# A change to a kernel

A Trainium2 kernel in raw Bass. Each change is traced through the code before it is run; then its result is given, and at the end why.

## The inputs

From the reference program:

~~~python
D_MODEL = 1024
BATCH = 1
SEQ = 512
DEPTH = 1
DEC_BATCH = 1
DEC_SEQ = 512
PAST_LEN = 128
GRID_W = 64
QBLK = 128
D_PLE = 256
EPS = 1e-6
H_A = 4
DH_A = 64
W_A = H_A * 2 * DH_A
H_B = 8
KV_B = 2
REP_B = H_B // KV_B
DH_B = 64
W_B = H_B * DH_B
ROPE_THETA = 10000.0
H_C = 8
DH_C = 64
W_C = H_C * DH_C
NA_ROWS = 8
NA_COLS = 16
T5_BUCKETS = 32
T5_MAX_DIST = 128
IN_SIZES = (
    2 * H_A * DH_A, 2 * H_A * DH_A, W_A, W_A,
    W_B, KV_B * DH_B, KV_B * DH_B, W_B,
    W_C, W_C, W_C, W_C,
    3 * D_MODEL,
)
IN_W = sum(IN_SIZES)
kernel_name = "hybrid_diff_gqa_natten_encoder"
_drawn_inputs = setup_inputs
def setup_inputs(seed: int = 0) -> dict:
    key = jax.random.key(seed)
    ks = jax.random.split(key, 20)
    f32 = jnp.float32
    def nrm(k, shape, scale):
        return jax.random.normal(k, shape, f32) * scale
    return {
        "x_prompt": nrm(ks[0], (BATCH, SEQ, D_MODEL), 1.0),
        "x_sample": nrm(ks[1], (DEC_BATCH, DEC_SEQ, D_MODEL), 1.0),
        "p_prompt": nrm(ks[2], (DEPTH, BATCH, SEQ, D_PLE), 1.0),
        "p_sample": nrm(ks[3], (DEPTH, DEC_BATCH, DEC_SEQ, D_PLE), 1.0),
        "t5_table": nrm(ks[4], (T5_BUCKETS, 2 * H_A), 0.2),
        "pre_norm_g": 1.0 + nrm(ks[5], (DEPTH, D_MODEL), 0.1),
        "w_in": nrm(ks[6], (DEPTH, D_MODEL, IN_W), D_MODEL ** -0.5),
        "lambda_qk": nrm(ks[7], (DEPTH, 4, DH_A), 0.1),
        "subln_g": 1.0 + nrm(ks[8], (DEPTH, 2 * DH_A), 0.1),
        "q_norm_g": 1.0 + nrm(ks[9], (DEPTH, DH_B), 0.1),
        "k_norm_g": 1.0 + nrm(ks[10], (DEPTH, DH_B), 0.1),
        "na_rpb": nrm(ks[11], (DEPTH, H_C, 2 * NA_ROWS - 1, 2 * NA_COLS - 1), 0.2),
        "w_branch_a": nrm(ks[12], (DEPTH, W_A, D_MODEL), W_A ** -0.5),
        "w_branch_b": nrm(ks[13], (DEPTH, W_B, D_MODEL), W_B ** -0.5),
        "w_branch_c": nrm(ks[14], (DEPTH, W_C, D_MODEL), W_C ** -0.5),
        "w_out": nrm(ks[15], (DEPTH, D_MODEL, D_MODEL), D_MODEL ** -0.5),
        "post_norm_g": 1.0 + nrm(ks[16], (DEPTH, D_MODEL), 0.1),
        "w_ple_proj": nrm(ks[17], (DEPTH, D_PLE, D_MODEL), D_PLE ** -0.5),
        "w_ple_gate": nrm(ks[18], (DEPTH, D_MODEL, D_MODEL), D_MODEL ** -0.5),
    }
def setup_inputs(seed=0):
    import zlib
    import numpy as np
    out = dict(_drawn_inputs(seed))
    spreads = {}
    factors = {'q_norm_g': 8.0, 'k_norm_g': 8.0, 'na_rpb': 3.795}
    for name, (base, spread) in spreads.items():
        noise = np.random.default_rng([zlib.crc32(name.encode()), seed]).standard_normal(out[name].shape)
        drawn = base * np.exp(spread * noise) if base else spread * noise
        out[name] = __import__('jax').numpy.asarray(drawn.astype(out[name].dtype))
    for name, factor in factors.items():
        out[name] = (out[name] * factor).astype(out[name].dtype)
    return out
~~~

## The kernel

This version passes the check below. Parts that the changes do not touch are left out, as marked.

~~~python
import concourse.bass as bass
from concourse import mybir
from contextlib import ExitStack
F32 = mybir.dt.float32
F32R = mybir.dt.float32r
ALU = mybir.AluOpType
ACT = mybir.ActivationFunctionType
AX = mybir.AxisListType
P = 128
D = 1024
KC = D // P
TOK = 1024
TILES = TOK // P
GROUPS = 2
SEQ = TOK // GROUPS
QT = SEQ // P
GRID_W = 64
ROWS = SEQ // GRID_W
CB = P // ROWS
HD = 64
UNITS = 4
D_PLE = 256
T5 = 32
REL = 2 * SEQ - 1
ZW = 16 * 6 + 64 * 7 + 16
WIN = (ROWS - 1) * GRID_W + 48
NBIAS = 7 * P
# ... lines 28 to 31 left out
LEAD = 8
# ... lines 33 to 35 left out
C_KEYS = [(0, 2), (0, 3), (1, 4), (2, 4)]
C_BIAS = [0, 2 * P, 2 * P, 5 * P]
N_A = 0
N_KQV = 16
N_MERGE = [19, 42, 74]
# ... lines 41 to 49 stand in the diff
    with ExitStack() as ctx:
        def sb(name, shape, dt=F32):
            return ctx.enter_context(nc.sbuf_tensor(name, shape, dt))
        def sem(name):
            return ctx.enter_context(nc.semaphore(name))
        h_hi = sb("h_hi", [P, KC, TOK], F32R)
        h_lo = sb("h_lo", [P, KC, TOK], F32R)
# ... lines 57 to 64 left out
        vg = sb("vg", [P, TOK])
# ... lines 66 to 68 left out
        tables = sb("tables", [P, 2 * NBIAS + ZW])
        w_hi = sb("w_hi", [P, 2, TOK], F32R)
        w_lo = sb("w_lo", [P, 2, TOK], F32R)
        stage = sb("stage", [P, 2, TOK])
# ... lines 73 to 76 left out
        ps = ctx.enter_context(nc.psum_tensor("ps", [P, 8, 512], F32))
        bias = tables[:, 0:2 * NBIAS].rearrange("p (e n) -> p e n", e=2)
# ... lines 79 to 84 stand in the diff
        ones2 = small[:, 4:6]
        lam_sum = small[:, 6:8]
        lam_exp = small[:, 8:10]
        x_ss = small[:, 16:24]
        x_rstd = small[:, 24:32]
# ... lines 90 to 92 left out
        const_in = sem("const_in")
        x_in = [sem(f"x_in{i}") for i in range(4)]
        lam_summed = sem("lambda_summed")
        lam_exped = sem("lambda_exp")
        ones_ready = sem("ones_ready")
        f_turned = sem("t5_bias_in_psum")
        f_saved = sem("t5_bias_in_sbuf")
        f_stored = sem("t5_bias_in_dram")
        raw_in = sem("raw_bias_in")
        raw_used = sem("raw_bias_spread")
        bias_ready = sem("bias_ready")
        w_in_slot = [sem("stage0_in"), sem("stage1_in")]
        w_hi_done = sem("w_hi_done")
        w_ready = sem("w_split")
        block_done = sem("block_done")
        x_sq = sem("x_squared")
        x_var = sem("x_variance")
        x_pow = sem("x_rstd_ready")
        x_scaled = sem("x_scaled")
        x_turned = sem("x_turned")
        h_hi_done = sem("h_hi_done")
        h_ready = sem("h_split")
        q_hi_done = sem("q_hi_done")
        q_ready = sem("q_split")
        k_hi_done = sem("k_hi_done")
        k_ready = sem("k_split")
        plain = sem("plain_saved")
        turned = sem("plain_turned")
        v_hi_done = sem("v_hi_done")
        v_ready = sem("v_split")
# ... lines 123 to 132 left out
        maxed = sem("max_ready")
# ... lines 134 to 144 left out
        y_ready = sem("y_written")
# ... lines 146 to 153 left out
        y_split = sem("y_split")
        mg_tanh = sem("merge_tanh_done")
        merged = sem("merged")
# ... lines 157 to 159 left out
        pool_entered = sem("gpsimd_entered")
        g_in = sem("post_gain_in")
# ... lines 162 to 167 stand in the diff
        r_pow = sem("out_rstd")
        x2_ready = sem("x2_ready")
        x2_copied = sem("x2_copied")
        x2_turned = sem("x2_turned")
# ... lines 172 to 181 left out
        banks = lambda b: ps[:, b:b + 2, :].rearrange("p b n -> p (b n)")
        flat = lambda t: t[:, :, :].rearrange("p a n -> p (a n)")
        x_row = lambda t: m[:, t, :, :].rearrange("p k q -> p (k q)")
        y_row = lambda i: y[:, bass.ds(i, 1), :].rearrange("p a n -> p (a n)")
        s_row = lambda slot: s[:, slot, :, :].rearrange("p e n -> p (e n)")
        m_tile = lambda t: m[:, bass.ds(t, 1), :, :].rearrange("p t k q -> p (t k q)")
        flat4 = lambda t: t[:, :, :, :].rearrange("p a b n -> p (a b n)")
        y_hi, y_lo = flat4(pt_hi), flat4(pt_lo)
        lhs = [(q_hi, q_lo), (k_hi, k_lo)]
        pg_parts = [(y_hi, y_lo), (h_hi[:, 0:4, :].rearrange("p a n -> p (a n)"), h_lo[:, 0:4, :].rearrange("p a n -> p (a n)"))]
        p_hi, p_lo = flat(v_hi), flat(v_lo)
# ... lines 193 to 198 stand in the diff
        RAW_ROW = [2 * NBIAS + ZW, P]
        def skewed(base, first, dims):
            return bass.AP(tensor=base.tensor, offset=base.offset + first, ap=dims)
# ... lines 202 to 205 left out
        def turned_probs(pt, j, near, both):
            g, qt = divmod(j, QT)
            lo, hi = C_KEYS[qt] if near else (0, QT)
            cols = slice(qt * P, (qt + 1) * P)
# ... lines 210 to 220 left out
            def loop(self, i, per):
                self.start, self.per = self.base + self.n, per
                self.base, self.n = self.start + i * per, 0
            def leave(self, iterations):
                assert self.n == self.per, (self.n, self.per)
                self.base, self.n = self.start + iterations * self.per, 0
        block = ctx.enter_context(nc.Block())
        @block.sync
        def _(sp):
            def load_w(n, slot, src):
                sp.wait_ge(w_ready, LEAD + n - 1)
                sp.dma_start(stage[:, slot, 0:src.shape[-1]], src).then_inc(w_in_slot[slot], 16)
            def one(blocks, i):
                return blocks[bass.ds(i, 1)].rearrange("a p n -> (a p) n")
# ... lines 235 to 244 left out
            def load_rope(gain, swapped):
                sp.dma_start(rope_tab[:, 0:512], rope_cos).then_inc(rope_in, 16)
                sp.dma_start(rope_tab[:, 512:1024], rope_sin).then_inc(rope_in, 16)
                sp.dma_start(rope_tab[:, 1024:1152], gain.broadcast_to([P, P])).then_inc(rope_in, 16)
                sp.dma_start(rope_tab[:, 1152:1280], swapped.broadcast_to([P, P])).then_inc(rope_in, 16)
# ... lines 250 to 279 stand in the diff
                load_w(N_MERGE[0] + f, (N_MERGE[0] + f) % 2, w_gates[f])
            sp.wait_ge(roped, LEAD + 1)
            load_rope(q_g, q_g_swapped)
            load_merge_rest(0)
            with sp.Fori(0, UNITS - 1) as i:
# ... lines 285 to 289 left out
            with sp.Fori(0, UNITS) as i:
                for slot in range(4):
                    load_w(N_C + 4 * i + slot, slot % 2, one(w_qkvg_c, 4 * i + slot))
                    if slot % 2 == 1:
                        half = slot // 2
                        sp.wait_ge(rope_turned, LEAD + UNITS + 1)
                        sp.wait_ge(raw_used, LEAD + 8 + 2 * i + half)
                        row = rpb[bass.ds(2 * i + half, 1), :]
                        sp.dma_start(raw[:, 0:WIN], skewed(row, 0, [[GRID_W, ROWS], [1, CB], [1, WIN]])) \
# ... lines 299 to 308 stand in the diff
            sp.dma_start(p_raw, p_feat).then_inc(p_in, 16)
            for c in range(2):
                load_w(N_PG[0] + c, c, w_pg[c])
            with sp.Fori(1, TILES // 2) as i:
                for c in range(2):
                    load_w(N_PG[0] + 2 * i + c, c, one(w_pg, 2 * i + c))
                    sp.wait_ge(x2_ready, LEAD + 2 * i + c - 1)
                    sp.dma_start(y[:, c, :], one(x_tok, 2 * i + c)).then_inc(xr_in[c], 16)
# ... lines 317 to 336 left out
        def _(pool):
            steps = Steps(pool_step)
            def inv_sqrt(dst, src, signal):
                n = src.shape[-1]
                nc.gpsimd.tensor_tensor(dst, src, neg_half.broadcast_to([P, n]), ALU.pow).then_inc(signal, 1)
# ... lines 342 to 349 stand in the diff
                hi = w_hi[:, slot, 0:width] if hi is None else hi
                nc.gpsimd.tensor_tensor(dst, stage[:, slot, 0:width], f32(hi), ALU.subtract).then_inc(w_ready, 1)
            def split_merge(b, chunks):
                n, slot = N_MERGE[b], N_MERGE[b] % 2
                with pool.Fori(chunks.start, chunks.stop) as f:
# ... lines 355 to 357 left out
            with pool.Fori(0, UNITS) as i:
                split_w(N_A + 4 * i + 1, 1)
                pool.wait_ge(maxed, LEAD + 8 * i)
                for part in range(2):
                    pool.wait_ge(raw_in, 32 * i + 16 * part + 16)
# ... lines 363 to 400 left out
            with pool.Fori(0, UNITS) as i:
                split_w(N_C + 4 * i + 1, 1)
                pool.wait_ge(maxed, LEAD + 8 * (2 * UNITS + i))
                for half in range(2):
                    pool.wait_ge(raw_in, 16 * 8 + 32 * i + 16 * half + 16)
                    first = 0
                    for kind, (t0, nt) in enumerate([(1, 2), (0, 3), (0, 2)]):
                        last = nc.gpsimd.tensor_tensor(
# ... lines 409 to 413 left out
                    last.then_inc(raw_used, 1)
                    pool.wait_ge(raw_used, LEAD + 8 + 2 * i + half + 1)
                pool.sem_inc(bias_ready, 1)
                for k in range(2, 5):
                    split_w(N_C + 4 * i + k, k % 2)
            split_w(N_MERGE[2] + 1, 1)
# ... lines 420 to 435 stand in the diff
                    split_w(N_PG[1] + 2 * i + c, c, dst=pg_parts[1][1][:, cols], width=512,
                            hi=pg_parts[1][0][:, cols])
        @block.tensor
        def _(pe):
            mm = nc.tensor.matmul
            for signal in (f_turned, x_turned, block_done, turned, rope_turned, scores, p_turned, mixed,
                           ss_done, spread, r_done, x2_turned, pe_done):
                pe.sem_inc(signal, LEAD)
# ... lines 444 to 450 left out
            def project(n, slot, bank, chunks=range(KC)):
                if 0 in chunks:
                    pe.wait_ge(w_ready, LEAD + n + 1)
                for k in chunks:
                    done = project_part(slot, bank, k, k == 0, k == KC - 1)
                if KC - 1 in chunks:
                    done.then_inc(block_done, 1)
            def turn(src, bank, signal):
                for t in range(TILES):
                    done = nc.tensor.transpose(banks(bank)[:, t * P:(t + 1) * P], src[:, t * P:(t + 1) * P],
                                               ident[:, :])
                done.then_inc(signal, 1)
# ... lines 463 to 559 left out
            def merge_branch(b, f, n, slot):
                pe.wait_ge(merged, LEAD + b * KC + f)
                pe.wait_ge(w_ready, LEAD + n + 1)
                for c in range(UNITS):
                    if isinstance(f, int) and f == 0:
                        pe.wait_ge(y_split, LEAD + UNITS * b + c + 1)
# ... lines 566 to 570 left out
                done.then_inc(block_done, 1)
            def merge_rest(b):
# ... lines 573 to 576 left out
                with pe.Fori(1, KC // 2 - 1) as j:
                    for c in range(2):
                        f = 2 * j + c
                        merge_branch(b, f, n + 2 + 4 * j + 2 * c, slot)
# ... lines 581 to 600 stand in the diff
                n = N_A + 4 * i
                attend_qkv(i, i, n, False, False, GATE_SHARES_A, i, i, squares_taken)
                finish(i, False, False, lambda chunks: project(n + 4, 0, 4, chunks), lambda: project(n + 5, 1, 6))
# ... lines 604 to 609 left out
            pe.wait_ge(w_ready, LEAD + N_KQV + 2)
# ... lines 611 to 697 left out
            pe.wait_ge(merged, LEAD + 2 * KC)
# ... lines 699 to 707 left out
            finish(u, True, True, lambda chunks: project(N_MERGE[2], 0, 4, chunks), lambda: None)
            project(N_MERGE[2] + 1, 1, 6)
# ... lines 710 to 732 stand in the diff
                pe.wait_ge(x2_split, LEAD + t + 1)
                pe.wait_ge(o_ready, LEAD + t - 1)
                for k in range(KC):
                    for part, (a, w) in enumerate([(a_hi, g_hi), (a_hi, g_lo), (a_lo, g_hi)]):
# ... lines 737 to 750 stand in the diff
                with pe.Fori(0, TILES // 2 - 1) as i:
# ... lines 752 to 758 left out
                    turn_x2(last + 2, 0)
# ... lines 760 to 766 stand in the diff
            def split_w(n, slot, uses, dst=None, width=TOK):
                act.wait_ge(w_in_slot[slot], 16 * uses)
                if dst is None:
                    act.wait_ge(block_done, LEAD + n - 1)
                    dst = w_hi[:, slot, 0:width]
                nc.scalar.copy(dst, stage[:, slot, 0:width]).then_inc(w_hi_done, 1)
            def to_hi(dst, bank, scale, signal):
                nc.scalar.activation(dst, banks(bank), ACT.Copy, scale=scale).then_inc(signal, 1)
            def exp_probs(u, t, near, both):
                qt = t % QT
                lo, hi = C_KEYS[qt] if near else (0, QT)
                act.wait_ge(maxed, LEAD + 8 * u + t + 1)
                if both and not near:
                    act.wait_ge(p_turned, LEAD + 8 * u + t - 1)
                for e in range(2):
                    dst = s[:, t % 2, e, 0:(hi - lo) * P]
# ... lines 783 to 877 left out
            def merge_tanh(b, f, n, c):
                act.wait_ge(block_done, LEAD + n + 1)
                act.wait_ge(merged, LEAD + b * KC + f - 1)
                nc.scalar.activation(s_row(c), banks(4 + 2 * c), ACT.Tanh, scale=0.5).then_inc(mg_tanh, 1)
            def merge(b, split_out=None):
                n, slot = N_MERGE[b], N_MERGE[b] % 2
                uses = lambda k: (n + k) // 2 + 1
                def chunk(j, c):
                    k = 2 * c
                    split_w(n + 3 + k + 4 * j, 1 - slot, uses(3 + k) + 2 * j)
                    merge_tanh(b, 2 * j + c + 1, n + 1 + k + 4 * j, 1 - c)
                    split_w(n + 4 + k + 4 * j, slot, uses(4 + k) + 2 * j, width=512)
                for c in range(2):
                    chunk(0, c)
                with act.Fori(1, KC // 2 - 1) as j:
                    for c in range(2):
                        chunk(j, c)
                split_w(n + 15, 1 - slot, uses(15), width=512)
                merge_tanh(b, 7, n + 13, 1)
            act.wait_ge(f_turned, LEAD + 1)
# ... lines 898 to 913 stand in the diff
                attend_qkv(i, n, uses, False, False, 8, i + 1)
# ... lines 915 to 983 left out
            split_w(N_MERGE[2] + 2, 0, N_MERGE[2] // 2 + 2, width=512)
            merge_tanh(2, 0, N_MERGE[2], 0)
            for c in range(UNITS):
# ... lines 987 to 994 stand in the diff
                nc.scalar.activation(lhs[c][0][:, :], m_tile(2 * i + c), ACT.Copy, scale=0.5) \
                    .then_inc(mt_hi_done, 1)
            def out_tile(i, c, last):
                if c == 0:
                    m_hi(i, 1)
                elif not last:
# ... lines 1001 to 1022 stand in the diff
                nc.scalar.copy(p_hi[:, c * 256:(c + 1) * 256], p_raw[:, bass.ds((2 * i + c) * 256, 256)]) \
                    .then_inc(p_hi_done, 1)
            def embed(half, i, c, follow, copy):
# ... lines 1026 to 1030 left out
                if half == 0:
                    split_w(N_PG[1] + 2 * i + c, c, N_PG[1] // 2 + i + 1,
                            dst=pg_parts[1][0][:, bass.ds((2 * i + c) * 512, 512)], width=512)
                act.wait_ge(pe_done, LEAD + t + 1)
# ... lines 1035 to 1046 stand in the diff
                    embed(half, i, 1, (half, i + 1, 0), (half, i + 1, 1))
                embed(half, TILES // 2 - 1, 0, (half, TILES // 2 - 1, 1), (1, 0, 0) if half == 0 else None)
                embed(half, TILES // 2 - 1, 1, *([(1, 0, 0), (1, 0, 1)] if half == 0 else [None, None]))
        @block.vector
        def _(dve):
# ... lines 1052 to 1058 stand in the diff
                dve.sem_inc(signal, LEAD)
            def mean_square(ss, n, signal):
                nc.vector.tensor_scalar(ss, ss, 1.0 / n, EPS, ALU.mult, ALU.add).then_inc(signal, 1)
            def find_max(u, t, near, both):
                qt = t % QT
                lo, hi = C_KEYS[qt] if near else (0, QT)
                width = (hi - lo) * P
                dve.wait_ge(scores, LEAD + 8 * u + t + 1)
                st = stat[:, t % 2, :]
                if both and not near:
                    nc.vector.tensor_reduce(st[:, 2:4], ps[:, 4 + 2 * (t % 2):6 + 2 * (t % 2), :], AX.X, ALU.max,
                                            negate=True).then_inc(maxed, 1)
# ... lines 1071 to 1073 left out
                first = C_BIAS[qt] if near else (QT - 1 - qt) * P
# ... lines 1075 to 1162 left out
            def save_squares(i):
                dve.wait_ge(ss_done, LEAD + i + 1)
                nc.vector.tensor_copy(a_ss[:, bass.ds(8 * i, 8)], ps[:, 2, 0:16:2]).then_inc(ss_saved, 1)
            def split_y(b, c):
                dve.wait_ge(y_hi_done, LEAD + b * UNITS + c + 1)
                sub(y_lo[:, c * TOK:(c + 1) * TOK], y[:, c, :], y_hi[:, c * TOK:(c + 1) * TOK]).then_inc(y_split, 1)
            def merge_add(b, f, n, c):
                dve.wait_ge(mg_tanh, LEAD + b * KC + f + 1)
                dve.wait_ge(block_done, LEAD + n + 1)
                m_f = m[:, :, bass.ds(f, 1), :].rearrange("p t k q -> p t (k q)")
                by_tile = lambda ap: ap.rearrange("p (t q) -> p t q", t=TILES)
                if b == 0:
                    stt(out=m_f, in0=by_tile(s_row(c)), scalar=1.0, in1=by_tile(banks(2)), op0=ALU.add,
                        op1=ALU.mult).then_inc(merged, 1)
                else:
# ... lines 1178 to 1184 stand in the diff
                chunk(0, 0)
                if between:
                    between()
                chunk(0, 1)
                with dve.Fori(1, KC // 2 - 1) as j:
                    steps.loop(j - 1, 0 if b == 0 else 2)
# ... lines 1191 to 1201 stand in the diff
            steps.done(dve, nc.vector.tensor_scalar(subg, subg, 1.0 - LAMBDA_INIT, None, ALU.mult))
# ... lines 1203 to 1222 stand in the diff
                steps.loop(i, 8 + 8)
                dve.wait_ge(bias_ready, LEAD + i + 1)
                attend_qkv(i, N_A + 4 * i, False, False, 8, i)
                finish(i, i, N_A + 4 * i, False, False, 8)
# ... lines 1227 to 1341 left out
            finish(u, last, n, True, True, 5)
            for g in range(GROUPS):
# ... lines 1344 to 1350 stand in the diff
                    op0=ALU.mult, op1=ALU.subtract).then_inc(mt_ready, 1)
            def out_tile(i, c, last):
                if c == 0:
# ... lines 1354 to 1359 stand in the diff
                dve.wait_ge(g_in, 16)
                steps.done(dve, stt(out=s_row(c), in0=banks(2 * c), scalar=x_rstd[:, c:c + 1], in1=vg[:, :],
# ... lines 1362 to 1375 stand in the diff
                sub(lhs[c][1][:, :], banks(4 + 2 * c), lhs[c][0][:, :]).then_inc(x2_split, 1)
                dve.wait_ge(p_hi_done, LEAD + t + 1)
                sub(p_lo[:, c * 256:(c + 1) * 256], p_raw[:, bass.ds((2 * i + c) * 256, 256)],
                    p_hi[:, c * 256:(c + 1) * 256]).then_inc(p_split, 1)
            def embed(half, i, c, follow):
                t = half * TILES + 2 * i + c
                if follow:
                    turned_lo(*follow)
                dve.wait_ge(e_tanh, LEAD + t + 1)
                steps.done(dve, stt(out=e_tile(c), in0=e_tile(c), scalar=1.0, in1=ps[:, 2 + c, :], op0=ALU.add,
                                    op1=ALU.mult))
# ... lines 1387 to 1393 stand in the diff
                    embed(half, i, 0, (half, i, 1))
                    embed(half, i, 1, (half, i + 1, 0))
                steps.leave(TILES // 2 - 1)
# ... lines 1397 to 1407 left out
def kernel(**inputs):
# ... lines 1409 to 1414 left out
    aq, ak, av, ag, bq, bk, bv, bg, cq, ck, cv, cg, mg = np.split(w_in, cuts, axis=1)
    def blocks(w, width):
        k = w.shape[0] // P
        return np.ascontiguousarray(
            w.reshape(k, P, -1, width).transpose(2, 1, 0, 3).reshape(-1, P, k * width))
    def zipped(*ws):
        return np.ascontiguousarray(np.stack([blocks(w, P) for w in ws], 1).reshape(-1, P, D))
# ... lines 1422 to 1427 left out
    queries_b, gates_b = blocks(bq[:, order], P), blocks(bg[:, order], P)
# ... lines 1429 to 1433 left out
    row = np.arange(SEQ) // GRID_W
# ... lines 1435 to 1437 left out
    def rope_rows(a):
        a = np.broadcast_to(a, (SEQ, 2, 2, n_freq)).reshape(ROWS, QT, CB, HD).transpose(0, 2, 1, 3)
        return np.ascontiguousarray(np.tile(a.reshape(P, QT, 1, HD), (1, 1, 2, 1)).reshape(P, -1))
# ... lines 1441 to 1446 left out
    mask = np.zeros((P, 3, 48), np.float32)
    for kind, start in enumerate([np.maximum(qcol - 8, 0), qcol - 8, np.minimum(qcol - 8, 0)]):
        inside = (rel_key[None] >= start[:, None]) & (rel_key[None] < start[:, None] + 16)
        mask[:, kind] = np.where(inside, 0.0, NEG)
# ... lines 1451 to 1458 stand in the diff
        w_branch=np.concatenate([blocks(f["w_branch_a"][0], P), blocks(f["w_branch_b"][0][order], P),
                                 blocks(f["w_branch_c"][0], P)]),
        w_out=np.ascontiguousarray(f["w_out"][0].reshape(KC, P, D)),
        w_pg=np.ascontiguousarray(f["w_ple_gate"][0].reshape(KC, P, 2, 512).transpose(2, 0, 1, 3)
                                  .reshape(2 * KC, P, 512)),
        w_pe=np.ascontiguousarray(f["w_ple_proj"][0].reshape(2, P, D)),
# ... lines 1465 to 1477 left out
    args = {name: nc.dram_tensor(f"in_{name}", a.shape, mybir.dt.from_np(a.dtype), kind="ExternalInput").ap()
            for name, a in data.items()}
    args["f_scratch"] = nc.dram_tensor("f_scratch", (8, TOK), F32, kind="Internal").ap()
    args["out"] = nc.dram_tensor("out", (TILES, P, D), F32, kind="ExternalOutput").ap()
# ... lines 1482 to 1485 left out
~~~

## The check

Each version is built for the chip and then run in the instruction-level simulator with its race detector on. The run must end, and the outputs must be finite and agree with the reference within bounds. A version can fail by a data race, a semaphore race, a deadlock, NaN or inf, wrong values, a read of memory that it has not written, or a refusal by the build. The simulator fills memory that was never written with NaN and refuses most reads of bytes that still belong to an earlier tile.

## Change 1, to the kernel above

~~~diff
--- before.py
+++ after.py
@@ -41,9 +41,10 @@
 N_B = 35
 N_C = 58
 N_OUT = 90
-N_PG = [N_OUT + KC, N_OUT + 2 * KC + 2]
-N_PE = N_OUT + 2 * KC
-def build_program(nc, w_qkvg_a, w_kqv_b, w_qg_b, w_qkvg_c, w_gates, w_branch, w_out, w_pg, w_pe,
+EARLY = KC - 2
+N_PG = [N_OUT + 2, N_OUT + KC + 4]
+N_PE = N_OUT + KC + 2
+def build_program(nc, w_qkvg_a, w_qg_b, w_qkvg_c, w_gates, w_branch, w_out, w_pg, w_pe,
                   x_tok, p_feat, t5_table, t5_onehot, lambda_rows, pre_g, post_g, subln_g,
                   rope_cos, rope_sin, q_g, q_g_swapped, k_g, k_g_swapped, rpb, c_mask, ident_in,
                   f_scratch, out):
@@ -79,6 +80,8 @@
         raw = tables[:, 2 * NBIAS:]
         rope_tab = tables[:, 0:1280]
         rope_buf = tables[:, 1280:1280 + TOK]
+        lambda_in = tables[:, 256:256 + 4 * HD]
+        copy_of_x = [tables[:, c * TOK:(c + 1) * TOK] for c in range(2)]
         neg_half = small[:, 0:1]
         lam = small[:, 1:2]
         subg = small[:, 2:3]
@@ -162,6 +165,11 @@
         xr_in = [sem("x_again0"), sem("x_again1")]
         mt_hi_done = sem("mt_hi_done")
         mt_ready = sem("mt_split")
+        out_w_in = [sem(f"w_out_in{k}") for k in range(EARLY)]
+        out_w_hi_done = sem("w_out_hi_done")
+        out_w_split = sem("w_out_split")
+        first_hi_done = sem("first_mt_hi_done")
+        first_ready = sem("first_mt_split")
         r_done = sem("out_projected")
         r_sq = sem("out_squared")
         r_var = sem("out_variance")
@@ -193,6 +201,9 @@
         p_raw = y[:, 2:4, :].rearrange("p a n -> p (a n)")
         o_tile = lambda c: y[:, c, 0:512]
         e_tile = lambda c: vg[:, c * 512:(c + 1) * 512]
+        out_early = [y[:, k, :] for k in range(UNITS)] + [vg[:, :], rope_buf]
+        FIRST = (KC - 1) * P
+        X_BANKS = [2, 6, 0]
         ones_sq = m[:, 7, 0, :]
         y_squares = [x_row(5)[:, 0:SEQ], x_row(6)[:, 0:SEQ]]
         diagonals = [x_row(c)[:, 0:SEQ] for c in range(4)]
@@ -250,30 +261,29 @@
             sp.dma_start(ident[:, :], ident_in).then_inc(const_in, 16)
             sp.dma_start(vg[:, :], pre_g.broadcast_to([P, D])).then_inc(const_in, 16)
             sp.dma_start(tables[0:T5, 0:8], t5_table).then_inc(const_in, 16)
-            sp.dma_start(stage[0:T5, 0, :], t5_onehot).then_inc(const_in, 16)
+            sp.dma_start(y[0:T5, 1, :], t5_onehot).then_inc(const_in, 16)
             sp.dma_start(subg, subln_g).then_inc(const_in, 16)
-            sp.dma_start(stage[:, 1, 0:4 * HD], lambda_rows.broadcast_to([P, 4 * HD])).then_inc(const_in, 16)
+            sp.dma_start(lambda_in, lambda_rows.broadcast_to([P, 4 * HD])).then_inc(const_in, 16)
             sp.dma_start(mask[:, :, :], c_mask).then_inc(const_in, 16)
             for c in range(4):
+                if c == 3:
+                    load_w(N_A, 0, w_qkvg_a[0])
                 sp.dma_start(m[:, 2 * c:2 * c + 2, :, :].rearrange("p t k q -> p t (k q)"),
                              x_tok[2 * c:2 * c + 2].rearrange("t p d -> p t d")).then_inc(x_in[c], 16)
+            load_w(N_A + 1, 1, w_qkvg_a[1])
             sp.wait_ge(f_saved, LEAD + 1)
             sp.dma_start(f_scratch, y[0:8, 0, :]).then_inc(f_stored, 16)
             sp.wait_ge(f_stored, 16)
-            sp.wait_ge(lam_summed, LEAD + 1)
             for c in range(2):
                 sp.sem_inc(o_stored[c], LEAD)
             with sp.Fori(0, UNITS) as i:
-                for slot in range(4):
-                    load_w(N_A + 4 * i + slot, slot % 2, one(w_qkvg_a, 4 * i + slot))
-                    if slot % 2 == 1:
-                        part = slot // 2
-                        sp.wait_ge(raw_used, LEAD + 2 * i + part)
-                        row = f_scratch[bass.ds(2 * i + part, 1), :]
-                        sp.dma_start(raw[:, 0:ZW], skewed(row, 0, [[GRID_W, ROWS], [1, CB], [1, ZW]])) \
-                            .then_inc(raw_in, 16)
-            for n in range(3):
-                load_w(N_KQV + n, n % 2, w_kqv_b[n])
+                for part in range(2):
+                    sp.wait_ge(raw_used, LEAD + 2 * i + part)
+                    row = f_scratch[bass.ds(2 * i + part, 1), :]
+                    sp.dma_start(raw[:, 0:ZW], skewed(row, 0, [[GRID_W, ROWS], [1, CB], [1, ZW]])).then_inc(raw_in, 16)
+                    for k in range(2):
+                        load_w(N_A + 4 * i + 2 + 2 * part + k, k, one(w_qkvg_a, 4 * i + 2 + 2 * part + k))
+            load_w(N_KQV + 2, 0, w_qkvg_a[N_KQV + 2])
             sp.wait_ge(maxed, LEAD + 8 * UNITS)
             load_rope(k_g, k_g_swapped)
             for f in range(2):
@@ -299,10 +309,14 @@
                             .then_inc(raw_in, 16)
             load_merge_start(2)
             load_merge_rest(2)
-            with sp.Fori(0, KC // 2) as i:
-                for slot in range(2):
-                    load_w(N_OUT + 2 * i + slot, slot, one(w_out, 2 * i + slot))
-            sp.wait_ge(merged, LEAD + 3 * KC)
+            sp.wait_ge(y_split, LEAD + 3 * UNITS)
+            sp.wait_ge(y_ready, LEAD + 6 * UNITS)
+            sp.wait_ge(maxed, LEAD + 24 * UNITS)
+            for k in range(EARLY):
+                sp.dma_start(out_early[k], w_out[k]).then_inc(out_w_in[k], 16)
+            for k in range(2):
+                load_w(N_OUT + k, k, w_out[EARLY + k])
+            sp.wait_ge(out_w_split, LEAD + EARLY)
             sp.dma_start(vg[:, :], post_g.broadcast_to([P, D])).then_inc(g_in, 16)
             for c in range(2):
                 sp.dma_start(y[:, c, :], x_tok[c]).then_inc(xr_in[c], 16)
@@ -342,8 +356,9 @@
             for signal in (raw_used, bias_ready, x_pow, head_pow, y_pow, r_pow, v_zeroed, w_ready, pool_step):
                 pool.sem_inc(signal, LEAD)
             steps.done(pool, nc.gpsimd.memset(neg_half, -0.5))
-            pool.wait_ge(x_var, LEAD + 1)
-            inv_sqrt(x_rstd, x_ss, x_pow)
+            for c in range(TILES // 2):
+                pool.wait_ge(x_var, LEAD + c + 1)
+                inv_sqrt(x_rstd[:, 2 * c:2 * c + 2], x_ss[:, 2 * c:2 * c + 2], x_pow)
             def split_w(n, slot, dst=None, width=TOK, hi=None):
                 pool.wait_ge(w_hi_done, LEAD + n + 1)
                 dst = w_lo[:, slot, 0:width] if dst is None else dst
@@ -420,16 +435,21 @@
             split_w(N_MERGE[2] + 2, 0, width=512)
             split_merge(2, range(0, KC - 2))
             split_w(N_MERGE[2] + 15, 1, width=512)
-            for k in range(KC):
-                split_w(N_OUT + k, k % 2, dst=h_lo[:, k, :], hi=h_hi[:, k, :])
-            with pool.Fori(0, TILES // 2) as i:
+            for k in range(2):
+                split_w(N_OUT + k, k, dst=h_lo[:, EARLY + k, :], hi=h_hi[:, EARLY + k, :])
+            def out_tile(i, c, last):
+                cols = bass.ds((2 * i + c) * 512, 512)
+                split_w(N_PG[0] + 2 * i + c, c, dst=y_lo[:, cols], width=512, hi=y_hi[:, cols])
+                if last:
+                    for k in range(2):
+                        split_w(N_PE + k, k, dst=w_lo[:, k, :])
+                pool.wait_ge(r_var, LEAD + 2 * i + c + 1)
+                inv_sqrt(x_rstd[:, c:c + 1], x_ss[:, c:c + 1], r_pow)
+            with pool.Fori(0, TILES // 2 - 1) as i:
                 for c in range(2):
-                    cols = bass.ds((2 * i + c) * 512, 512)
-                    split_w(N_PG[0] + 2 * i + c, c, dst=y_lo[:, cols], width=512, hi=y_hi[:, cols])
-                    pool.wait_ge(r_var, LEAD + 2 * i + c + 1)
-                    inv_sqrt(x_rstd[:, c:c + 1], x_ss[:, c:c + 1], r_pow)
+                    out_tile(i, c, False)
             for c in range(2):
-                split_w(N_PE + c, c, dst=w_lo[:, c, :])
+                out_tile(TILES // 2 - 1, c, c == 1)
             with pool.Fori(0, TILES // 2) as i:
                 for c in range(2):
                     cols = bass.ds((2 * i + c) * 512, 512)
@@ -581,20 +601,32 @@
                         merge_gate(b, f + 2, n + 3 + 4 * j + 2 * c, 1 - slot, c)
                 merge_branch(b, 6, n + 14, slot)
                 merge_branch(b, 7, n + 15, 1 - slot)
+            def first_product(g, chunks):
+                if 0 in chunks:
+                    pe.wait_ge(w_ready, LEAD + N_A + 1)
+                    pe.wait_ge(h_ready, LEAD + (g + 1) * QT)
+                for k in chunks:
+                    for part, (w, h) in enumerate([(w_hi, h_hi), (w_hi, h_lo), (w_lo, h_hi)]):
+                        done = mm(ps[:, 4 + g, :], w[:, 0, k * P:(k + 1) * P], h[:, k, g * SEQ:(g + 1) * SEQ],
+                                  start=k == 0 and part == 0, stop=k == KC - 1 and part == 2)
+                return done
             pe.wait_ge(const_in, 16 * 7)
             for c in range(2):
-                done = mm(ps[0:8, c, :], tables[0:T5, 0:8], stage[0:T5, 0, c * 512:(c + 1) * 512],
+                done = mm(ps[0:8, c, :], tables[0:T5, 0:8], y[0:T5, 1, c * 512:(c + 1) * 512],
                           start=True, stop=True)
             done.then_inc(f_turned, 1)
             for t in range(TILES):
                 pe.wait_ge(x_scaled, LEAD + t + 1)
-                if t == 3:
+                if t == 2:
                     pe.wait_ge(f_saved, LEAD + 1)
+                if t >= 3:
+                    pe.wait_ge(h_ready, LEAD + t - 2)
+                turn(x_row(t), X_BANKS[t % 3], x_turned)
                 if t >= 4:
-                    pe.wait_ge(h_ready, LEAD + t - 3)
-                turn(x_row(t), (2 + 2 * t) % 8, x_turned)
+                    first_product(0, range(2 * t - 8, 2 * t - 6))
             pe.wait_ge(h_ready, LEAD + TILES)
-            project(N_A, 0, 4)
+            done = first_product(1, range(KC))
+            done.then_inc(block_done, 1)
             project(N_A + 1, 1, 6)
             project(N_A + 2, 0, 0)
             with pe.Fori(0, UNITS - 1) as i:
@@ -710,23 +742,31 @@
             outputs_taken(3 * UNITS)
             merge_branch(2, 0, N_MERGE[2] + 2, 0)
             merge_rest(2)
-            with pe.Fori(0, TILES // 2) as i:
-                for c in range(2):
-                    a_hi, a_lo = lhs[c]
+            def out_tile(i, c):
+                a_hi, a_lo = lhs[c]
+                first = isinstance(i, int) and i == 0 and c == 0
+                if first:
+                    pe.wait_ge(out_w_split, LEAD + EARLY)
+                    pe.wait_ge(first_ready, LEAD + 1)
+                    pe.wait_ge(merged, LEAD + 3 * KC - 1)
+                else:
                     pe.wait_ge(mt_ready, LEAD + 2 * i + c + 1)
                     pe.wait_ge(x2_ready, LEAD + 2 * i + c - 1)
-                    for k in range(KC):
-                        pe.wait_ge(w_ready, LEAD + N_OUT + k + 1)
-                        for part, (a, w) in enumerate([(a_hi, h_hi), (a_hi, h_lo), (a_lo, h_hi)]):
-                            for nb in range(2):
-                                done = mm(ps[:, 2 * c + nb, :], a[:, k * P:(k + 1) * P],
-                                          w[:, k, nb * 512:(nb + 1) * 512],
-                                          start=k == 0 and part == 0, stop=k == KC - 1 and part == 2)
-                    done.then_inc(r_done, 1)
+                for k in range(KC):
+                    if first and k >= EARLY:
+                        pe.wait_ge(w_ready, LEAD + N_OUT + k - EARLY + 1)
+                    if first and k == KC - 1:
+                        pe.wait_ge(mt_ready, LEAD + 1)
+                    for part, (a, w) in enumerate([(a_hi, h_hi), (a_hi, h_lo), (a_lo, h_hi)]):
+                        for nb in range(2):
+                            done = mm(ps[:, 2 * c + nb, :], a[:, k * P:(k + 1) * P],
+                                      w[:, k, nb * 512:(nb + 1) * 512],
+                                      start=k == 0 and part == 0, stop=k == KC - 1 and part == 2)
+                done.then_inc(r_done, 1)
             def turn_x2(t, c):
                 pe.wait_ge(x2_copied, LEAD + t + 1)
                 pe.wait_ge(x2_split, LEAD + t - 1)
-                turn(s_row(c), 4 + 2 * c, x2_turned)
+                turn(copy_of_x[c], 4 + 2 * c, x2_turned)
             def embed(t, c, half):
                 a_hi, a_lo = lhs[c]
                 g_hi, g_lo = pg_parts[half]
@@ -737,14 +777,22 @@
                         mm(ps[:, c, :], a[:, k * P:(k + 1) * P], w[:, k * 512:(k + 1) * 512],
                            start=k == 0 and part == 0, stop=k == KC - 1 and part == 2)
                 pe.wait_ge(p_split, LEAD + t + 1)
+                pe.wait_ge(x2_ready, LEAD + TILES)
                 for k in range(2):
                     for part, (a, w) in enumerate([(p_hi, w_hi), (p_hi, w_lo), (p_lo, w_hi)]):
                         done = mm(ps[:, 2 + c, :], a[:, (2 * c + k) * P:(2 * c + k + 1) * P],
                                   w[:, k, half * 512:(half + 1) * 512],
                                   start=k == 0 and part == 0, stop=k == 1 and part == 2)
                 done.then_inc(pe_done, 1)
-            pe.wait_ge(x2_ready, LEAD + TILES)
+            for c in range(2):
+                out_tile(0, c)
+            with pe.Fori(1, TILES // 2 - 1) as i:
+                for c in range(2):
+                    out_tile(i, c)
+            out_tile(TILES // 2 - 1, 0)
             turn_x2(0, 0)
+            out_tile(TILES // 2 - 1, 1)
+            pe.wait_ge(x2_ready, LEAD + TILES - 1)
             for half in range(2):
                 pe.wait_ge(w_ready, LEAD + N_PG[half] + KC)
                 pe.wait_ge(w_ready, LEAD + N_PE + 2)
@@ -760,7 +808,7 @@
                 embed(last + 1, 1, half)
         @block.scalar
         def _(act):
-            for signal in (f_saved, x_sq, h_hi_done, lam_exped, w_hi_done, q_hi_done, k_hi_done, v_hi_done,
+            for signal in (f_saved, x_sq, h_hi_done, out_w_hi_done, first_hi_done, lam_exped, w_hi_done, q_hi_done, k_hi_done, v_hi_done,
                            plain, squared, exped, scaled, pt_hi_done, tanh_done, y_sq, y_hi_done, mg_tanh,
                            mt_hi_done, x2_copied, r_sq, x2_hi_done, p_hi_done, e_tanh):
                 act.sem_inc(signal, LEAD)
@@ -898,16 +946,21 @@
             nc.scalar.copy(y[0:8, 0, :], ps[0:8, 0:2, :].rearrange("p b n -> p (b n)")).then_inc(f_saved, 1)
             act.wait_ge(lam_summed, LEAD + 1)
             nc.scalar.activation(lam_exp, lam_sum, ACT.Exp).then_inc(lam_exped, 1)
-            for t in range(TILES):
+            def square_x(t):
                 act.wait_ge(x_in[t // 2], 16)
                 act.wait_ge(x_sq, LEAD + t - 1)
                 nc.scalar.activation(y[:, 2 + t % 2, :], x_row(t), ACT.Square, accum_out=x_ss[:, t:t + 1]) \
                     .then_inc(x_sq, 1)
+            for t in range(5):
+                square_x(t)
             for t in range(TILES):
+                if t + 5 < TILES:
+                    square_x(t + 5)
+                if t == 3:
+                    split_w(0, 0, 1)
                 act.wait_ge(x_turned, LEAD + t + 1)
                 nc.scalar.copy(h_hi[:, :, t * P:(t + 1) * P],
-                               banks((2 + 2 * t) % 8).rearrange("p (k q) -> p k q", k=KC)).then_inc(h_hi_done, 1)
-            split_w(0, 0, 1)
+                               banks(X_BANKS[t % 3]).rearrange("p (k q) -> p k q", k=KC)).then_inc(h_hi_done, 1)
             first_qkv(0, N_A, 1)
             with act.Fori(0, UNITS - 1) as i:
                 n, uses = N_A + 4 * i, N_A // 2 + 2 + 2 * i
@@ -987,8 +1040,17 @@
                 split_y(2, c)
             merge(2)
             act.wait_ge(block_done, LEAD + N_MERGE[2] + 14)
-            for k in range(KC):
-                split_w(N_OUT + k, k % 2, (N_OUT + k) // 2 + 1, dst=h_hi[:, k, :])
+            for k in range(EARLY):
+                act.wait_ge(out_w_in[k], 16)
+                nc.scalar.copy(h_hi[:, k, :], out_early[k]).then_inc(out_w_hi_done, 1)
+            act.wait_ge(merged, LEAD + 3 * KC - 1)
+            nc.scalar.activation(lhs[0][0][:, 0:FIRST], x_row(0)[:, 0:FIRST], ACT.Copy, scale=0.5) \
+                .then_inc(first_hi_done, 1)
+            for k in range(2):
+                split_w(N_OUT + k, k, N_OUT // 2 + 1, dst=h_hi[:, EARLY + k, :])
+            act.wait_ge(merged, LEAD + 3 * KC)
+            nc.scalar.activation(lhs[0][0][:, FIRST:], x_row(0)[:, FIRST:], ACT.Copy, scale=0.5) \
+                .then_inc(mt_hi_done, 1)
             def m_hi(i, c):
                 act.wait_ge(r_done, LEAD + 2 * i + c - 1)
                 act.wait_ge(merged, LEAD + 3 * KC)
@@ -1001,22 +1063,21 @@
                     m_hi(i + 1, 0)
                 split_w(N_PG[0] + 2 * i + c, c, N_PG[0] // 2 + i + 1,
                         dst=y_hi[:, bass.ds((2 * i + c) * 512, 512)], width=512)
+                if last and c == 0:
+                    copy_x2(0, 0, 0)
+                    copy_x2(0, 0, 1)
+                if last and c == 1:
+                    for k in range(2):
+                        split_w(N_PE + k, k, N_PE // 2 + 1, dst=w_hi[:, k, :])
+                    turned_hi(0, 0, 0)
                 act.wait_ge(r_done, LEAD + 2 * i + c + 1)
                 act.wait_ge(x2_ready, LEAD + 2 * i + c - 1)
                 nc.scalar.activation(s_row(c), banks(2 * c), ACT.Square, accum_out=x_ss[:, c:c + 1]) \
                     .then_inc(r_sq, 1)
-            m_hi(0, 0)
-            with act.Fori(0, TILES // 2 - 1) as i:
-                for c in range(2):
-                    out_tile(i, c, False)
-            for c in range(2):
-                out_tile(TILES // 2 - 1, c, True)
-            for c in range(2):
-                split_w(N_PE + c, c, N_PE // 2 + 1, dst=w_hi[:, c, :])
             def turned_hi(half, i, c):
                 t = half * TILES + 2 * i + c
                 act.wait_ge(x2_turned, LEAD + t + 1)
-                act.wait_ge(r_done, LEAD + TILES)
+                act.wait_ge(r_done, LEAD + TILES - 1 + (0 if isinstance(t, int) and t == 0 else 1))
                 act.wait_ge(pe_done, LEAD + t - 1)
                 to_hi(lhs[c][0][:, :], 4 + 2 * c, 1.0, x2_hi_done)
                 act.wait_ge(p_in, 16)
@@ -1035,12 +1096,14 @@
                 act.wait_ge(o_ready, LEAD + t - 1)
                 nc.scalar.activation(e_tile(c), ps[:, c, :], ACT.Tanh, scale=0.5).then_inc(e_tanh, 1)
             def copy_x2(half, i, c):
-                act.wait_ge(x2_ready, LEAD + TILES)
+                act.wait_ge(x2_ready, LEAD + (TILES if not isinstance(i, int) or i or half else c + 1))
                 act.wait_ge(x2_turned, LEAD + half * TILES + 2 * i + c - 1)
-                nc.scalar.copy(s_row(c), m_tile(2 * i + c)).then_inc(x2_copied, 1)
-            copy_x2(0, 0, 0)
-            copy_x2(0, 0, 1)
-            turned_hi(0, 0, 0)
+                nc.scalar.copy(copy_of_x[c], m_tile(2 * i + c)).then_inc(x2_copied, 1)
+            with act.Fori(0, TILES // 2 - 1) as i:
+                for c in range(2):
+                    out_tile(i, c, False)
+            for c in range(2):
+                out_tile(TILES // 2 - 1, c, True)
             for half in range(2):
                 with act.Fori(0, TILES // 2 - 1) as i:
                     embed(half, i, 0, (half, i, 1), (half, i + 1, 0))
@@ -1052,7 +1115,7 @@
             steps = Steps(dve_step)
             sub = lambda out, whole, hi: nc.vector.tensor_tensor(out, whole, f32(hi), ALU.subtract)
             stt = nc.vector.scalar_tensor_tensor
-            for signal in (ones_ready, lam_summed, x_var, x_scaled, h_ready, q_ready, k_ready, v_ready,
+            for signal in (ones_ready, lam_summed, x_var, x_scaled, h_ready, out_w_split, first_ready, q_ready, k_ready, v_ready,
                            head_var, rotated, roped, maxed, lam_scale, normed, pt_ready, gate_ready, y_ready, ss_saved, a_var,
                            diag_ready, y_normed, y_split, merged, mt_ready, r_var, x2_ready, x2_split,
                            p_split, o_ready, dve_step):
@@ -1178,7 +1241,7 @@
                     steps.done(dve, stt(out=s_row(c), in0=s_row(c), scalar=1.0, in1=banks(2), op0=ALU.add,
                                         op1=ALU.mult))
                     nc.vector.tensor_tensor(m_f, m_f, by_tile(s_row(c)), ALU.add).then_inc(merged, 1)
-            def merge(b, between=None):
+            def merge(b, between=None, before_6=None, before_7=None):
                 n, slot = N_MERGE[b], N_MERGE[b] % 2
                 def chunk(j, c):
                     merge_add(b, 2 * j + c, n + 2 + 2 * c + 4 * j, c)
@@ -1191,11 +1254,15 @@
                     for c in range(2):
                         chunk(j, c)
                 steps.leave(KC // 2 - 2)
+                if before_6:
+                    before_6()
                 merge_add(b, 6, n + 14, 0)
+                if before_7:
+                    before_7()
                 merge_add(b, 7, n + 15, 1)
             dve.wait_ge(const_in, 16 * 7)
             steps.done(dve, nc.vector.memset(ones2, 1.0))
-            rows = stage[:, 1, 0:4 * HD].rearrange("p (a b d) -> p a b d", a=2, b=2)
+            rows = lambda_in.rearrange("p (a b d) -> p a b d", a=2, b=2)
             prod = s[:, 0, 0, 0:2 * HD].rearrange("p (a d) -> p a d", a=2)
             steps.done(dve, nc.vector.tensor_tensor(prod, rows[:, :, 0, :], rows[:, :, 1, :], ALU.mult))
             nc.vector.tensor_reduce(lam_sum, prod, AX.X, ALU.add).then_inc(lam_summed, 1)
@@ -1203,20 +1270,26 @@
             dve.wait_ge(lam_exped, LEAD + 1)
             steps.done(dve, nc.vector.tensor_tensor(lam, lam_exp[:, 0:1], lam_exp[:, 1:2], ALU.subtract))
             steps.done(dve, nc.vector.tensor_scalar(lam, lam, LAMBDA_INIT, None, ALU.add))
-            dve.wait_ge(x_sq, LEAD + TILES)
-            mean_square(x_ss, D, x_var)
-            dve.wait_ge(x_pow, LEAD + 1)
             def h_lo_part(t):
                 dve.wait_ge(h_hi_done, LEAD + t + 1)
-                sub(h_lo[:, :, t * P:(t + 1) * P], banks((2 + 2 * t) % 8).rearrange("p (k q) -> p k q", k=KC),
+                sub(h_lo[:, :, t * P:(t + 1) * P], banks(X_BANKS[t % 3]).rearrange("p (k q) -> p k q", k=KC),
                     h_hi[:, :, t * P:(t + 1) * P]).then_inc(h_ready, 1)
-            for t in range(TILES):
-                stt(out=x_row(t), in0=x_row(t), scalar=x_rstd[:, t:t + 1], in1=vg[:, :], op0=ALU.mult,
-                    op1=ALU.mult).then_inc(x_scaled, 1)
-                if t >= 2:
-                    h_lo_part(t - 2)
-            for t in range(TILES - 2, TILES):
-                h_lo_part(t)
+            def mean_square_x(c):
+                dve.wait_ge(x_sq, LEAD + 2 * c + 2)
+                mean_square(x_ss[:, 2 * c:2 * c + 2], D, x_var)
+            mean_square_x(0)
+            for c in range(TILES // 2):
+                dve.wait_ge(x_pow, LEAD + c + 1)
+                for t in range(2 * c, 2 * c + 2):
+                    stt(out=x_row(t), in0=x_row(t), scalar=x_rstd[:, t:t + 1], in1=vg[:, :], op0=ALU.mult,
+                        op1=ALU.mult).then_inc(x_scaled, 1)
+                if c + 1 < TILES // 2:
+                    mean_square_x(c + 1)
+                if c >= 1:
+                    h_lo_part(2 * c - 2)
+                    h_lo_part(2 * c - 1)
+            h_lo_part(TILES - 2)
+            h_lo_part(TILES - 1)
             dve.wait_ge(f_stored, 16)
             first_qkv(0, N_A, 0)
             with dve.Fori(0, UNITS - 1) as i:
@@ -1344,7 +1417,19 @@
                 take_y(u, last, g, False)
             for c in range(UNITS):
                 split_y(2, c)
-            merge(2)
+            def out_w_lo(chunks):
+                for k in chunks:
+                    dve.wait_ge(out_w_hi_done, LEAD + k + 1)
+                    sub(h_lo[:, k, :], out_early[k], h_hi[:, k, :]).then_inc(out_w_split, 1)
+            def first_lo():
+                out_w_lo(range(4, EARLY))
+                dve.wait_ge(first_hi_done, LEAD + 1)
+                stt(out=lhs[0][1][:, 0:FIRST], in0=x_row(0)[:, 0:FIRST], scalar=0.5,
+                    in1=f32(lhs[0][0][:, 0:FIRST]), op0=ALU.mult, op1=ALU.subtract).then_inc(first_ready, 1)
+            merge(2, before_6=lambda: out_w_lo(range(4)), before_7=first_lo)
+            dve.wait_ge(mt_hi_done, LEAD + 1)
+            stt(out=lhs[0][1][:, FIRST:], in0=x_row(0)[:, FIRST:], scalar=0.5, in1=f32(lhs[0][0][:, FIRST:]),
+                op0=ALU.mult, op1=ALU.subtract).then_inc(mt_ready, 1)
             def m_lo(i, c):
                 dve.wait_ge(mt_hi_done, LEAD + 2 * i + c + 1)
                 stt(out=lhs[c][1][:, :], in0=m_tile(2 * i + c), scalar=0.5, in1=f32(lhs[c][0][:, :]),
@@ -1354,6 +1439,8 @@
                     m_lo(i, 1)
                 elif not last:
                     m_lo(i + 1, 0)
+                if last and c == 1:
+                    turned_lo(0, 0, 0)
                 dve.wait_ge(r_sq, LEAD + 2 * i + c + 1)
                 mean_square(x_ss[:, c:c + 1], D, r_var)
                 dve.wait_ge(r_pow, LEAD + 2 * i + c + 1)
@@ -1362,14 +1449,6 @@
                                     op0=ALU.mult, op1=ALU.mult))
                 dve.wait_ge(xr_in[c], 16 * (i + 1))
                 nc.vector.tensor_tensor(m_tile(2 * i + c), s_row(c), y[:, c, :], ALU.add).then_inc(x2_ready, 1)
-            m_lo(0, 0)
-            with dve.Fori(0, TILES // 2 - 1) as i:
-                steps.loop(i, 2)
-                for c in range(2):
-                    out_tile(i, c, False)
-            steps.leave(TILES // 2 - 1)
-            for c in range(2):
-                out_tile(TILES // 2 - 1, c, True)
             def turned_lo(half, i, c):
                 t = half * TILES + 2 * i + c
                 dve.wait_ge(x2_hi_done, LEAD + t + 1)
@@ -1387,7 +1466,13 @@
                 dve.wait_ge(o_stored[c], LEAD + 16 * (half * (TILES // 2) + i))
                 stt(out=o_tile(c), in0=e_tile(c), scalar=0.5, in1=m_tile(2 * i + c)[:, half * 512:(half + 1) * 512],
                     op0=ALU.mult, op1=ALU.add).then_inc(o_ready, 1)
-            turned_lo(0, 0, 0)
+            with dve.Fori(0, TILES // 2 - 1) as i:
+                steps.loop(i, 2)
+                for c in range(2):
+                    out_tile(i, c, False)
+            steps.leave(TILES // 2 - 1)
+            for c in range(2):
+                out_tile(TILES // 2 - 1, c, True)
             for half in range(2):
                 with dve.Fori(0, TILES // 2 - 1) as i:
                     steps.loop(i, 2)
@@ -1451,8 +1536,7 @@
     rpb = np.zeros((8, 2 * ROWS - 1, 64), np.float32)
     rpb[:, :, 16:47] = f["na_rpb"][0][:, ::-1, ::-1]
     data = dict(
-        w_qkvg_a=zipped(aq, ak, av, ag),
-        w_kqv_b=np.stack([blocks(bk, P)[0], queries_b[0], blocks(bv, P)[0]]),
+        w_qkvg_a=np.concatenate([zipped(aq, ak, av, ag), blocks(bk, P), queries_b[0:1], blocks(bv, P)]),
         w_qg_b=np.stack([queries_b[1], gates_b[0], queries_b[2], gates_b[1], queries_b[3], gates_b[2], gates_b[3]]),
         w_qkvg_c=zipped(cq, ck, cv, cg),
         w_gates=blocks(mg, P),
~~~

### Trace

1. Hunks in order.
- Constants: `EARLY`=6, `N_PG`=[92,102], `N_PE`=100; `w_kqv_b` leaves the signature.
- `lambda_in` = tables 256:512, `copy_of_x` = tables 0:1024 and 1024:2048.
- New semaphores: six `out_w_in`, `out_w_hi_done`, `out_w_split`, `first_hi_done`, `first_ready`.
- `out_early`: y rows 0..3, vg, rope_buf; `X_BANKS`=[2,6,0].
- SP: one-hot goes to y row 1, weights 0 and 1 load early, the `lam_summed` wait goes, the A loop is reordered; later, six direct w_out loads.
- Pool: x rstd in four pairs; the split of w_out shrinks to two chunks; the N_PE splits move into the last out tile.
- PE: `first_product`, new x banks, out tiles partly unrolled, `turn_x2(0,0)` moved up.
- ACT, DVE: matching splits, `copy_x2` to tables, the first tile in two pieces.
- Host: `w_qkvg_a` grows by three blocks.

2. Host and counts. `zipped` gives 16 blocks; bk, query 0 and bv add indices 16, 17, 18, the old N_KQV order. The A loop loads n=4i+2+2part+k: 2..5 at i=0, 14..17 at i=3; then 18 in slot 0. Loads 0 and 1 precede it. Slot 0 takes the even n, so use counts hold: n=90 is the 46th (`N_OUT // 2 + 1`), 92 the 47th, 100 the 51st, 102 the 52nd.

3. Can the reordered A loop lock? At i, raw 2i waits `raw_used` LEAD+2i. Load 4i+2 needs blocks through 4i split and load 4i+3 needs 4i+1. Pool splits 4i+1 before spreading either raw row. Loads 4i+4 and 4i+5 need 4i+2 and 4i+3, split after both spreads, and both raw rows are already issued. At i=3 the waits are on blocks through 15. No cycle.

4. Does removing `sp.wait_ge(lam_summed, LEAD + 1)` expose `lambda_in`? Pool later writes bias over tables 256:512. Pool's `split_w(N_A + 4 * i + 1, 1)` waits `w_hi_done` LEAD+2; ACT issues both copies after its own `act.wait_ge(lam_summed, LEAD + 1)`. The DVE product precedes that increment through `steps.done`. The T5 table read by PE is covered by `f_saved` in the same chain. The one-hot in y row 1 meets neither row 0 (f) nor rows 2 and 3 (squares). Closed.

5. Preamble by hand. ACT squares 0..4, reusing a junk row only after `x_sq` LEAD+t-1. DVE c=0 needs x_sq 2, Pool returns x_pow 1, tiles 0 and 1 are scaled. At c=1 it asks x_sq 6, whose square 5 stands at ACT t=0 ahead of the x_turned wait. At c=2 it asks x_sq 8; square 7 stands at ACT t=2, after the copy of tile 1, which PE turns without waiting on DVE's later work. Scaling in place follows both squares of the pair.

6. Banks in the preamble. Tiles 0,1,2 use 2-3, 6-7, 0-1. Tile 2 waits `f_saved`, so the f result is out of 0-1. Tile 3 reuses 2-3 after h_ready 1; tile 4 reuses 6-7 after h_ready 2; tile 7 takes 6-7 after h_ready 5. h_ready follows ACT's copy too, so both readers are finished.

`first_product(0, ...)` at t=4 needs h_ready 4 and w_ready 1. DVE gives tiles 2 and 3 at c=2, after x_var 4, so Pool has left its rstd loop and can split block 0; ACT's `split_w(0, 0, 1)` at t=3 comes before its wait on turn 4, and PE issued turn 3 earlier. No cycle. Chunks 0-1, 2-3, 4-5, 6-7 accumulate in bank 4 with start only at k=0. The transposes between go to other banks, and the PSUM page of the Trainium skill limits a first matmul's clearing to its own bank. Group 1 fills bank 5 after h_ready 8 and posts the single `block_done`.

7. Are the `out_early` destinations free? y rows: `y_split` 12 follows ACT's y_hi copy and the DVE subtraction. Tables: `maxed` LEAD+96 is the twelfth unit's last max; the printed lines leave out the bias add, but Pool's raw reads precede `bias_ready`. vg's use within attention is not printed; `y_ready` LEAD+24 fits twelve units times two `take_y` calls, whose increments are left out.

8. h_hi is overwritten while gates read it? ACT waits `block_done` LEAD+88, blocks through 87, and the last gate is n+13=87. Branches do not read h. h_lo chunks 0 to 5 are written by DVE after `out_w_hi_done`, chunks 6 and 7 by Pool after `w_hi_done`, whose ACT copies follow the same `block_done` wait. Closed.

9. Does `before_6` lock? DVE has done adds 0..5, merged 22. ACT's `merge_tanh(2, 7)` needs exactly merged 22 and block 87, then copies the six chunks. SP's load of n+15 needs block n+13 split, which does not depend on add 6. Then add 6 gives 23; ACT writes q_hi 0:896; DVE writes q_lo 0:896 after `first_hi_done`; add 7 follows. Its tanh was issued already. The last 128 columns wait merged 24 and give mt_hi_done 1, mt_ready 1, keeping later counts.

10. PE's first out tile writes banks 0-1, while branch results are in 2-3 and gates in 4-7. k=6,7 wait w_ready 91 and 92; k=7 waits mt_ready 1. Tile 1 in banks 2-3 waits mt_ready 2, after add 7 has read them.

11. SP loads post_g over vg, x over y rows 0-1 and p_raw over rows 2-3 after `out_w_split` 6: each subtraction there follows the ACT copy of the same bytes. The removed merged wait guarded nothing else printed.

12. The tail. ACT at (3,0) copies x2 tiles 0 and 1 into tables after x2_ready 1 and 2; rope_buf's weight was consumed long before. PE goes tile 6, `turn_x2(0,0)` into banks 4-5, tile 7. ACT at (3,1) splits 99, 100, 101, then `turned_hi` wants x2_turned 1 and r_done 7: tile 6 is the last reader of lhs[0], tile 7 uses lhs[1]. DVE's `turned_lo` follows x2_hi_done. Pool splits N_PE before r_var 8, which ACT's order matches. N_PE's load lines are left out; by the printed load_w it needs blocks through 99 only.

13. Does embedding overwrite live data? Banks 0-1 wait x2_ready 7, which covers tile 6. Banks 2-3 wait x2_ready 8 within `embed`. ACT's tanh into vg follows pe_done, hence that same wait, so tile 7's post gain has been read. N_PG[1] over h_hi follows ACT's r_done 8. w_hi and w_lo for N_PE follow merged 24.

14. Operands: copies to F32R by ACT, subtractions from SBUF on DVE, no Pool access to PSUM; every moved helper is defined before its call. No fault found. The riskiest new access is tile 0's rewrite of q_hi in `turned_hi` while tile 7 is pending, closed by its r_done LEAD+7 wait; the residue is the unseen `y_ready` total and vg use. The forecast is a pass.

Verdict before the run: it passes the check (chance of passing: 84 in 100).

### Result

The version passed the check.

## Why change 1 passed

A near version failed with a data race:

~~~text
PsumBankConflict: PSUM bank conflict (core 0): PE WRITE(ps) and the earlier DVE READ(ps) both use PSUM bank 4, partitions 0-31, and nothing orders them: the earlier instruction is DVE instruction #24 and engine PE is only synchronized with DVE instructions through #22.
Prior Instruction I-7016 : DVE TensorTensor wait:S[h_hi_done]>=14 out=[dt.float32r@h_lo_set+640:[[8192, 128], [1024, 8], [1, 128]]] in=[dt.float32@ps_set+2048:[[4096, 128], [1, 1024]], dt.float32@h_hi_set+640:[[8192, 128], [1024, 8], [1, 128]]] op=AluOpType.subtract  update:S[h_split]++1
[cut]
~~~

From that version to this one:

~~~diff
--- before.py
+++ after.py
@@ -204,4 +204,5 @@
         out_early = [y[:, k, :] for k in range(UNITS)] + [vg[:, :], rope_buf]
         FIRST = (KC - 1) * P
+        X_BANKS = [2, 6, 0]
         ones_sq = m[:, 7, 0, :]
         y_squares = [x_row(5)[:, 0:SEQ], x_row(6)[:, 0:SEQ]]
@@ -601,4 +602,13 @@
                 merge_branch(b, 6, n + 14, slot)
                 merge_branch(b, 7, n + 15, 1 - slot)
+            def first_product(g, chunks):
+                if 0 in chunks:
+                    pe.wait_ge(w_ready, LEAD + N_A + 1)
+                    pe.wait_ge(h_ready, LEAD + (g + 1) * QT)
+                for k in chunks:
+                    for part, (w, h) in enumerate([(w_hi, h_hi), (w_hi, h_lo), (w_lo, h_hi)]):
+                        done = mm(ps[:, 4 + g, :], w[:, 0, k * P:(k + 1) * P], h[:, k, g * SEQ:(g + 1) * SEQ],
+                                  start=k == 0 and part == 0, stop=k == KC - 1 and part == 2)
+                return done
             pe.wait_ge(const_in, 16 * 7)
             for c in range(2):
@@ -608,16 +618,13 @@
             for t in range(TILES):
                 pe.wait_ge(x_scaled, LEAD + t + 1)
-                if t == 3:
+                if t == 2:
                     pe.wait_ge(f_saved, LEAD + 1)
+                if t >= 3:
+                    pe.wait_ge(h_ready, LEAD + t - 2)
+                turn(x_row(t), X_BANKS[t % 3], x_turned)
                 if t >= 4:
-                    pe.wait_ge(h_ready, LEAD + t - 3)
-                turn(x_row(t), (2 + 2 * t) % 8, x_turned)
-            pe.wait_ge(w_ready, LEAD + N_A + 1)
-            for g in range(GROUPS):
-                pe.wait_ge(h_ready, LEAD + (g + 1) * QT)
-                for k in range(KC):
-                    for part, (w, h) in enumerate([(w_hi, h_hi), (w_hi, h_lo), (w_lo, h_hi)]):
-                        done = mm(ps[:, 4 + g, :], w[:, 0, k * P:(k + 1) * P], h[:, k, g * SEQ:(g + 1) * SEQ],
-                                  start=k == 0 and part == 0, stop=k == KC - 1 and part == 2)
+                    first_product(0, range(2 * t - 8, 2 * t - 6))
+            pe.wait_ge(h_ready, LEAD + TILES)
+            done = first_product(1, range(KC))
             done.then_inc(block_done, 1)
             project(N_A + 1, 1, 6)
@@ -950,8 +957,9 @@
                 if t + 5 < TILES:
                     square_x(t + 5)
+                if t == 3:
+                    split_w(0, 0, 1)
                 act.wait_ge(x_turned, LEAD + t + 1)
                 nc.scalar.copy(h_hi[:, :, t * P:(t + 1) * P],
-                               banks((2 + 2 * t) % 8).rearrange("p (k q) -> p k q", k=KC)).then_inc(h_hi_done, 1)
-            split_w(0, 0, 1)
+                               banks(X_BANKS[t % 3]).rearrange("p (k q) -> p k q", k=KC)).then_inc(h_hi_done, 1)
             first_qkv(0, N_A, 1)
             with act.Fori(0, UNITS - 1) as i:
@@ -1265,5 +1273,5 @@
             def h_lo_part(t):
                 dve.wait_ge(h_hi_done, LEAD + t + 1)
-                sub(h_lo[:, :, t * P:(t + 1) * P], banks((2 + 2 * t) % 8).rearrange("p (k q) -> p k q", k=KC),
+                sub(h_lo[:, :, t * P:(t + 1) * P], banks(X_BANKS[t % 3]).rearrange("p (k q) -> p k q", k=KC),
                     h_hi[:, :, t * P:(t + 1) * P]).then_inc(h_ready, 1)
             def mean_square_x(c):
~~~

The place most open to breakage is PSUM bank 4, where the first weight product now begins while x tiles are still being turned.

In the near version the x tiles used `banks((2 + 2 * t) % 8)`, so tiles 1 and 5 lay in banks 4-5. The message's DVE subtract writes `h_lo_set+640`, that is 5·128, and waits `h_hi_done` ≥ 14 = 8+6, so it is `h_lo_part(5)` reading bank 4. The PE write has no printed id, but turns 6 and 7 go to banks 6-7 and 0-1, so the next PE write to bank 4 after turn 5 is group 0's first matmul into `ps[:, 4 + g, :]`. Of DVE's semaphores PE had by then waited at most for `h_ready` LEAD+4 (tiles 0 to 3) and, for turn 7, `x_scaled` LEAD+8; its `w_ready` wait is on Pool and does not cover `h_lo_part(5)`. In DVE order the scale of tile 7 stands two instructions before `h_lo_part(5)`, which fits "through #22" against #24.

`X_BANKS = [2, 6, 0]` keeps every x tile out of banks 4-5, so the early product meets no pending reader there. Three pairs instead of four then need `pe.wait_ge(h_ready, LEAD + t - 2)`, which frees tile t-3's pair before tile t takes it. The f result in banks 0-1 is cleared for tile 2 by `f_saved`.

The message sets the rule: two engines on one bank and partitions need an order. The Trainium skill's PSUM page calls that a hardware collision.

In the kernel before the change, `project(N_A, 0, 4)` came after `pe.wait_ge(h_ready, LEAD + TILES)`, which protected the same bank.

The trace in hindsight. The forecast was right. Step 6 decided it: it lists the pairs 2-3, 6-7 and 0-1, checks the reuses by tiles 3, 4 and 7 against `h_ready` (those by tiles 5 and 6 follow the same rule but are not written out), and places the product in bank 4 (group 1 in bank 5). It does not say outright that no earlier reader of banks 4-5 remains, though its list implies it. Step 14 ranks the `q_hi` rewrite as riskiest; the near run points to bank 4.

Step 14 is also false in "subtractions from SBUF on DVE": the rewritten `h_lo_part` reads `banks(X_BANKS[t % 3])`, which is PSUM. One PSUM input is legal for VectorE.

Steps 7, 8 and 12 rested partly on left-out lines: `y_ready`'s total and vg's use, the branch reads, and N_PE's loads. The pass settles these for the simulator only; a chip was not run.

To carry over. When a matmul is moved up among transposes that still rotate through PSUM, list every bank of the rotation and check that the wait before the matmul covers the last reader of its own bank, not only the readiness of its operands.
